# A change to a kernel

A Trainium2 kernel in raw Bass. Each change is traced through the code before it is run; then its result is given, and at the end why.

## The inputs

From the reference program:

~~~python
D_MODEL = 2048
BATCH = 1
SEQ = 256
DEPTH = 1
DEC_BATCH = 8
DEC_SEQ = 4
PAST_LEN = 2048
PAGE_SIZE = 128
LRU_WIDTH = D_MODEL // 2
POOL_WIDTH = D_MODEL - LRU_WIDTH
MIX_WIDTH = LRU_WIDTH + POOL_WIDTH
LRU_HEADS = 8
LRU_HEAD_DIM = LRU_WIDTH // LRU_HEADS
CONV_WIDTH = 4
LRU_C = 8.0
POOL_WINDOWS = (2, 4, 8, 16)
POOL_GROUPS = len(POOL_WINDOWS)
POOL_GROUP_DIM = POOL_WIDTH // POOL_GROUPS
POOL_HIST = max(POOL_WINDOWS) - 1
PEER_HEADS = 8
PEER_NKEYS = 128
PEER_EXPERTS = PEER_NKEYS * PEER_NKEYS
PEER_TOPK = 16
PEER_DKEY = 256
PEER_DHALF = PEER_DKEY // 2
PEER_BLOCK = 128
N_MOD = 6
EPS = 1e-6
kernel_name = 'hymba_rglru_pool_peer_adaln_step'
~~~

The reference program's inputs, by name, type and shape:

~~~text
x_prompt: float32 [1, 256, 2048]
x_sample: float32 [8, 4, 2048]
c_prompt: float32 [1, 2048]
c_sample: float32 [8, 2048]
state_conv: float32 [1, 8, 3, 1024]
state_lru: float32 [1, 8, 1024]
state_pool: float32 [1, 8, 15, 1024]
w_ada: float32 [1, 2048, 12288]
b_ada: float32 [1, 12288]
norm1_g: float32 [1, 2048]
w_in: float32 [1, 2048, 3072]
conv_w: float32 [1, 4, 1024]
conv_b: float32 [1, 1024]
lru_wa: float32 [1, 8, 128, 128]
lru_ba: float32 [1, 8, 128]
lru_wx: float32 [1, 8, 128, 128]
lru_bx: float32 [1, 8, 128]
lru_lambda: float32 [1, 1024]
pool_w: float32 [1, 4, 256, 256]
pool_b: float32 [1, 4, 256]
pool_scale: float32 [1, 1024]
gnorm_lru_g: float32 [1, 1024]
gnorm_pool_g: float32 [1, 1024]
w_out: float32 [1, 2048, 2048]
norm2_g: float32 [1, 2048]
peer_wq: float32 [1, 2048, 2048]
peer_keys: float32 [1, 8, 2, 128, 128]
peer_u: float32 [1, 16384, 2048]
peer_v: float32 [1, 16384, 2048]
final_g: float32 [2048]
~~~

## The kernel

This version passes the check below. Parts that the changes do not touch are left out, as marked.

~~~python
import numpy as np
import concourse.bass as bass
from concourse import mybir
from contextlib import ExitStack, contextmanager
F = mybir.dt.float32
FR = mybir.dt.float32r
I32 = mybir.dt.int32
U32 = mybir.dt.uint32
ALU = mybir.AluOpType
ACT = mybir.ActivationFunctionType
AX = mybir.AxisListType
P = 128
D = 2048
DC = D // P
SEQ = 256
NB, NS = 8, 4
T = SEQ + NB * NS
NC = 1 + NB
LC = 8
CW = 4
# ... lines 21 to 24 left out
CS = CW - 1 + NS
CAT = CW - 1 + SEQ
CL = CAT + NB * CS
XL = CL - (CW - 1)
PS = HIST + NS
PAT = HIST + SEQ
PL = PAT + NB * PS
PAIRS = [(a, TOPK // (a + 1)) for a in range(8)]
NCAND = sum(n for _, n in PAIRS) + 8
TT = 3
TP = TT * P
RAW, SPL = 4, 2
NZ = 24
ORDER = [("ada", m, k) for m in range(2) for k in range(DC)]
_ada = [("ada", m, k) for m in range(2, 5) for k in range(DC)]
ORDER += _ada[:4]
_a = 4
for _b in range(8):
    _n = 3 if _b < 4 else 4
    _zs, _as = [("z", 3 * _b + _j) for _j in range(3)], _ada[_a:_a + _n]
    _a += _n
    ORDER += _zs + _as if _b < 7 else _as + _zs
ORDER += _ada[_a:]
O0 = len(ORDER)
Q0 = O0 + DC
M0 = Q0 + 2 * DC
ZP = NZ + 2 * DC
EG = 8
NG = P // EG
EARLY = (2, 3, 0, 1)
NE = len(EARLY) * EG
ND = NE - 5
# ... lines 57 to 63 stand in the diff
EXPS_AT = (9, 18, 26)
TURN_AT = (12, 21, ND - 1)
GATED = (0, 3, 4, 4, 4)
TCH = 16
NCH = T // TCH
_z = [ORDER.index(("z", n)) for n in range(NZ)]
POOL_AT = [_z[16] + 1 + (c + 1) // 2 for c in range(8)]
LRUW_AT = POOL_AT[7] + 1
# ... lines 72 to 77 stand in the diff
def u_unit(g):
# ... lines 79 to 86 stand in the diff
VOFF, _o = {}, 0
for _n, _w in VCOLS:
    VOFF[_n] = (_o, _w)
    _o += _w
NV = _o
NHIST = LC * NB * (CW - 1) + LC * NB * HIST
class Chain:
    def __init__(self, eng, sem):
        self.eng, self.sem, self.n, self.base = eng, sem, 0, None
# ... lines 96 to 98 left out
    def wait(self):
        self.eng.wait_ge(self.sem, self.n if self.base is None else self.base + (self.n - self.start))
# ... lines 101 to 104 left out
    def loop(self, first, end, per):
        count = end - first
        with self.eng.Fori(first, end) as i:
            self.start = self.n
            self.base = i * per + (self.n - first * per)
# ... lines 110 to 113 left out
def at_least(eng, sem, value):
    if not isinstance(value, int) or value > 0:
        eng.wait_ge(sem, value)
# ... lines 117 to 120 left out
def hybrid_step(nc, w_stream, vecs_d, c_d, hist_d, x_d, lruw_d, poolw_d, keys_d,
                o_y, o_conv, o_lru, o_pool):
    ctx = ExitStack()
    with ctx:
# ... lines 125 to 128 left out
        raw = sb("raw", [P, RAW, 2048])
        w_hi = sb("w_hi", [P, SPL, 2048], FR)
        w_lo = sb("w_lo", [P, SPL, 2048], FR)
# ... lines 132 to 135 left out
        mod = sb("mod", [P, 6, DC, NC])
        scale1 = sb("scale1", [P, DC, NC])
# ... lines 138 to 145 left out
        o_cv = sb("o_cv", [P, LC, NC, CW - 1])
        o_hl = sb("o_hl", [P, LC, NC])
# ... lines 148 to 162 left out
        def bank(b, n=512, at=0):
            return ps[:, b * 512 + at:b * 512 + at + n]
# ... lines 165 to 182 left out
        pcat, ucat = view(pcat_o, LC, PL), view(ucat_o, LC, CL)
        gate, hist = view(gate_o, LC, T), view(gate_o, NHIST)
        xc_f, sB = view(xc_o, LC, CL), view(xc_o, 6, PL)
        ra_f, dd = view(ra_o, LC, CL), view(ra_o, LC, T)
        ii_f, sA = view(ii_o, LC, CL), view(ii_o, LC, PL)
        xc, ra, ii = xc_f[:, :, 0:XL], ra_f[:, :, 0:XL], ii_f[:, :, 0:XL]
# ... lines 189 to 193 left out
        work1 = view(xc_o, DC, T)
        work2 = view(pcat_o, DC, T)
# ... lines 196 to 200 left out
        qT = view(carve(DC * T), DC, T)
# ... lines 202 to 229 left out
        raw_in = [sem(f"raw_in{i}") for i in range(RAW)]
        hi_ready, lo_ready = sem("hi_ready"), sem("lo_ready")
        pe_hi = sem("pe_hi")
        pe_unit = sem("pe_unit")
# ... lines 234 to 240 left out
        lo_pool = sem("lo_pool")
        modT_done, mod_ready = sem("modT_done"), sem("mod_ready")
        bank_free = [sem("bank0_free"), sem("bank1_free")]
        t_ready, ahi_ready, alo_ready = sem("t_ready"), sem("ahi_ready"), sem("alo_ready")
        hist_ready = sem("hist_ready")
        gate_ready = sem("gate_ready")
        states_saved, pool_saved = sem("states_saved"), sem("pool_saved")
# ... lines 248 to 251 left out
        scan_ready, hl_saved = sem("scan_ready"), sem("hl_saved")
# ... lines 253 to 268 left out
        def by_seq(t, start, step):
            return t[:, :, start:start + NB * step].rearrange("p c (b k) -> p c b k", k=step)
        def wait_evacuated(eng, n):
            eng.wait_ge(bank_free[0], n // 2)
            eng.wait_ge(bank_free[1], n // 2)
        block = ctx.enter_context(nc.Block())
        @block.sync
        def _(sp):
# ... lines 277 to 286 stand in the diff
                for k in range(RAW):
                    sp.wait_ge(lo_ready, i * RAW + lows(u0 + k))
                    sp.dma_start(raw[:, k, :], w_stream[i * RAW + (u0 + RAW + k)]).then_inc(raw_in[k], 16)
            sp.wait_ge(states_saved, 2)
            sp.dma_start(o_conv, o_cv[:, :, :, :]).then_inc(out_sem, 16)
            sp.wait_ge(hl_saved, 2)
            sp.dma_start(o_lru, o_hl[:, :, :]).then_inc(out_sem, 16)
            for q in range(NQ):
                c = slice(q * DC // NQ, (q + 1) * DC // NQ)
                sp.wait_ge(out_ready, q + 1)
                sp.dma_start(o_y[:, c], acc[:, c, :]).then_inc(out_sem, 16)
            sp.wait_ge(out_sem, 16 * (2 + NQ))
            sp.wait_ge(pool_saved, 16)
        @block.gpsimd
        def _(pool):
            ch = Chain(pool, pool_steps)
            nc.gpsimd.memset(csplit[:, :].bitcast(F), 0.0).then_inc(consts, 1)
# ... lines 304 to 312 left out
            for c in range(1, DC):
                ch.link(nc.gpsimd.tensor_tensor(work1[:, c, :], x[:, c, :], x[:, c, :], ALU.mult))
                n = nc.gpsimd.tensor_tensor(rstd[:, 1, :], rstd[:, 1, :], work1[:, c, :], ALU.add)
                if c < DC - 1:
                    ch.link(n)
            n.then_inc(sq_ready, 1)
# ... lines 319 to 324 stand in the diff
            nc.gpsimd.memset(pcat[:, :, 0:HIST], 0.0).then_inc(hist_ready, 1)
            for c in range(LC):
                nc.gpsimd.tensor_copy(ucat[:, c, CAT:CL].rearrange("p (b k) -> p b k", k=CS)[:, :, 0:CW - 1],
# ... lines 328 to 341 stand in the diff
                at_least(pool, cidx_used, i)
                for a, n in PAIRS:
                    o = sum(m for b, m in PAIRS if b < a)
                    nc.gpsimd.tensor_tensor(cidx[0:r, :, o:o + n], topf[0:r, :, 0, a:a + 1].to_broadcast([r, HEADS, n]),
# ... lines 346 to 358 stand in the diff
            pair_indices(1)
            lo_units(M0 + LISTS_AT[1], M0 + LISTS_AT[2])
            pair_indices(2)
            lo_units(M0 + LISTS_AT[2], P1)
            def times_gates(i):
                for h in range(4):
                    pool.wait_ge(pairs_ready, i * 4 + (h + 1))
                    g = idT[:, 2, bass.ds(i * 32 + 8 * h, 8)].unsqueeze(2).to_broadcast([P, 8, P])
                    nc.gpsimd.tensor_tensor(one2[:, h], one2[:, h], g, ALU.mult).then_inc(onehots_ready, 1)
            with pool.Fori(0, T // 32) as i:
                times_gates(i)
        @block.scalar
        def _(act):
            ch = Chain(act, act_steps)
# ... lines 373 to 383 stand in the diff
                if u >= SPL:
                    act.wait_ge(pe_hi, u - SPL + 1)
                    low_made(u - SPL)
                nc.scalar.activation(w_hi[:, s % SPL, :], raw[:, s, :], ACT.Copy).then_inc(hi_ready, 1)
            def hi_at(u, slot, u4):
                act.wait_ge(raw_in[slot], u4 * 16 + 16)
                act.wait_ge(pe_hi, u + (1 - SPL))
# ... lines 391 to 397 stand in the diff
                nc.scalar.activation(out, bank(bank_no, T), ACT.Sqrt, bias=epsc[:, :], scale=1.0 / width).then_inc(std_ready, 1)
            hi(0)
            act.wait_ge(in_c, 16)
            csil = view(gate_o + NHIST + DC * NC, DC, NC)
            nc.scalar.activation(csil, c_ap, ACT.Silu).then_inc(csil_ready, 1)
            act.wait_ge(csil_ready, 1)
            act.wait_ge(consts, 5)
            nc.scalar.activation(cpart[:, :, 0:NC], csil, ACT.Copy).then_inc(chi_ready, 1)
            def rows(part, base, bs):
                for b in bs:
                    at_least(act, modT_done, 4 * part + b - 1)
                    nc.scalar.activation(modrow[b % 2], bank(base + b)[0:2 * NC, :], ACT.Copy).then_inc(row_ready, 1)
            def high_quarters(before, between=lambda q: None):
                for q in range(NQ):
                    c = slice(q * DC // NQ, (q + 1) * DC // NQ)
                    act.wait_ge(t_ready, before + q + 1)
                    nc.scalar.activation(act_hi[:, c, :], work2[:, c, :], ACT.Copy).then_inc(ahi_ready, 1)
                    between(q)
            for u in range(2 * DC):
                hi(u + 1)
# ... lines 418 to 421 left out
                if u == DC - 1:
                    act.wait_ge(pe_unit, u + 1)
# ... lines 424 to 426 left out
                if u == 2 * DC - 1:
                    act.wait_ge(pe_unit, u + 1)
# ... lines 429 to 438 left out
            def lru_gate(c):
                act.wait_ge(lru_mm, c + 1)
                nc.scalar.activation(ra[:, c, :], bank(2, XL), ACT.Sigmoid, bias=vec("ba")[:, c:c + 1]).then_inc(act_steps, 1)
                nc.scalar.activation(ii[:, c, :], bank(3, XL), ACT.Sigmoid, bias=vec("bx")[:, c:c + 1]).then_inc(sig_ready, 1)
            def tanh_exp():
                act.wait_ge(loga_ready, 1)
                act.wait_ge(states_saved, 2)
# ... lines 446 to 448 left out
            def gate_gelu():
                wait_evacuated(act, NZ)
                nc.scalar.activation(gate, gate, ACT.Gelu_apprx_tanh).then_inc(gate_ready, 1)
            def multiplier():
                act.wait_ge(var_ready, 1)
                nc.scalar.activation(xc, xc, ACT.Sqrt).then_inc(mult_ready, 1)
# ... lines 455 to 469 left out
            at_unit(TAIL_AT + 6, lambda: group_squares(0, y_lru))
            at_unit(TAIL_AT + 7, lambda: group_squares(1, y_pool))
            at_unit(TAIL_AT + 9, lambda: stats(2, rstd[:, 0, :], D // 2, 2))
            at_unit(TAIL_AT + 9, lambda: stats(3, rstd[:, 1, :], D // 2, 3))
            at_unit(TAIL_AT + 11, lambda: group_high(0, y_lru))
            at_unit(TAIL_AT + 12, lambda: group_high(1, y_pool))
            for u in range(2 * DC, O0):
                if u > 2 * DC + 1:
                    hi(u + 1)
                if u == _z[7]:
                    act.dma_start(poolw, poolw_d).then_inc(in_poolw, 16)
                kind = ORDER[u - 1]
                if kind[0] == "z" and kind[1] >= 16:
                    n = kind[1]
                    act.wait_ge(pe_unit, u)
                    if n == 16:
                        act.wait_ge(hist_ready, 2 + 2 * LC)
                    nc.scalar.activation(gate[:, n - 16, :], bank(n % 2, T), ACT.Copy).then_inc(bank_free[n % 2], 1)
                for back, bs in ((0, (0, 1)), (1, (2, 3))):
                    k = ORDER[u - back]
                    if k[0] == "ada" and k[2] == DC - 1 and u - back >= 2 * DC and u < O0 - 1:
                        act.wait_ge(pe_unit, u - back + 1)
                        rows(k[1], 4, bs)
                for f in extra.get(u, []):
# ... lines 494 to 509 stand in the diff
                r = P if i < TT - 1 else T - (TT - 1) * P
                act.wait_ge(score_mm, i + 1)
                at_least(act, lists_ready, i * 2)
                for b in range(4):
                    n = nc.scalar.activation(sc[0:r, 4 * b:4 * b + 4, :], bank(4 + b)[0:r, :].rearrange("p (a n) -> p a n", n=P),
                                             ACT.Copy)
# ... lines 516 to 520 left out
            def early_gelu(n):
                nc.scalar.activation(gelq[:, n % (2 * EG), :], bank(n % 2, T), ACT.Gelu_apprx_tanh).then_inc(bank_free[n % 2], 1)
            def early_tile(n):
                g, k = EARLY[n // EG], n % EG
                hi(M0 + n + 1)
                act.wait_ge(pe_unit, M0 + n + 1)
# ... lines 527 to 560 left out
            def expert_tiles(hi_of, u, tile, par):
                for k in range(EG):
                    hi_of(k)
                    act.wait_ge(pe_unit, u(k) + 1)
                    nc.scalar.activation(gel[:, k % 2, :], bank(k % 2, T), ACT.Gelu_apprx_tanh).then_inc(bank_free[k % 2], 1)
# ... lines 566 to 572 left out
            for n, count in enumerate(GATED):
# ... lines 574 to 577 left out
                act.wait_ge(pe_unit, M0 + ND + n + 1)
# ... lines 579 to 591 left out
            for g in (1, 2):
                act.wait_ge(pe_unit, v_unit(g))
# ... lines 594 to 611 left out
        def _(dve):
# ... lines 613 to 615 left out
            def lo(u):
                s = u % RAW
                dve.wait_ge(hi_ready, u + 1)
                at_least(dve, pe_unit, u - SPL + 1)
                V.tensor_tensor(w_lo[:, s % SPL, :], raw[:, s, :], w_hi[:, s % SPL, :].bitcast(F), ALU.subtract).then_inc(lo_ready, 1)
            def lo_next(u0, i, per, k):
                n = u0 + k + 1
                s = n % RAW
                dve.wait_ge(hi_ready, i * per + (n + 1))
                dve.wait_ge(pe_unit, i * per + (n - SPL + 1))
                V.tensor_tensor(w_lo[:, s % SPL, :], raw[:, s, :], w_hi[:, s % SPL, :].bitcast(F), ALU.subtract).then_inc(lo_ready, 1)
            def modulate_quarters(out, scale, shift, before, lows_before, normed_too, between):
                def quarter(q):
                    c0, n = q * DC // NQ, DC // NQ
                    o = out[:, c0:c0 + n, :]
                    if normed_too:
                        link(V.tensor_tensor(o, x[:, c0:c0 + n, :], rstd[:, 0, :].unsqueeze(1).to_broadcast([P, n, T]), ALU.mult))
                    os = o[:, :, SEQ:T].rearrange("p c (b t) -> p c b t", t=NS)
                    for c in range(c0, c0 + n):
                        ch.done(V.tensor_scalar(out[:, c, 0:SEQ], out[:, c, 0:SEQ], scale[:, c, 0:1], shift[:, c, 0:1],
                                                ALU.mult, ALU.add))
                    link(V.tensor_tensor(os, os, scale[:, c0:c0 + n, 1:].unsqueeze(3).to_broadcast([P, n, NB, NS]), ALU.mult))
                    V.tensor_tensor(os, os, shift[:, c0:c0 + n, 1:].unsqueeze(3).to_broadcast([P, n, NB, NS]), ALU.add).then_inc(t_ready, 1)
                def low(q):
                    c = slice(q * DC // NQ, (q + 1) * DC // NQ)
                    dve.wait_ge(ahi_ready, before + q + 1)
                    dve.wait_ge(t_ready, before + q + 1)
                    V.tensor_tensor(act_lo[:, c, :], out[:, c, :], act_hi[:, c, :].bitcast(F), ALU.subtract).then_inc(alo_ready, 1)
                quarter(0)
                for q in range(1, NQ):
                    quarter(q)
                    low(q - 1)
                    between(q)
                low(NQ - 1)
                dve.wait_ge(alo_ready, lows_before + NQ)
# ... lines 651 to 653 left out
            lo(0)
            dve.wait_ge(chi_ready, 1)
            csil = view(gate_o + NHIST + DC * NC, DC, NC)
            V.tensor_tensor(cpart[:, :, NC:], csil, cpart[:, :, 0:NC].bitcast(F), ALU.subtract).then_inc(clo_ready, 1)
            dve.wait_ge(in_vecs, 16)
            bias = vec("b_ada").rearrange("p (m c) -> p m c", m=6)
            def mod_part(m, base):
                dve.wait_ge(modT_done, 4 * m + 4)
                mt = bank(base, DC * 2 * NC).rearrange("p (c n) -> p c n", n=2 * NC)
                link(V.tensor_tensor(mod[:, m, :, :], mt[:, :, 0:NC], bias[:, m, :].unsqueeze(2).to_broadcast([P, DC, NC]), ALU.add))
                V.tensor_tensor(mod[:, m, :, :], mod[:, m, :, :], mt[:, :, NC:2 * NC], ALU.add).then_inc(mod_ready, 1)
                if m in (1, 4):
                    dve.wait_ge(mod_ready, m + 1)
                    s, g = (scale1, "norm1") if m == 1 else (scale2, "norm2")
                    link(V.tensor_scalar(s[:, :, :], mod[:, m, :, :], 1.0, None, ALU.add))
                    link(V.tensor_tensor(s[:, :, :], s[:, :, :], vec(g).unsqueeze(2).to_broadcast([P, DC, NC]), ALU.mult))
            for u in range(2 * DC):
                lo(u + 1)
                if u == 12:
                    dve.wait_ge(std_ready, 1)
                    V.reciprocal(rstd[:, 0, :], rstd[:, 0, :]).then_inc(rstd_ready, 1)
                if u == DC + 2:
# ... lines 676 to 682 stand in the diff
                win = WINDOWS[g]
                p = pcat[:, 2 * g:2 * g + 2, :]
                d = dd[:, 2 * g:2 * g + 2, :]
                s = s[:, c0:c0 + 2, :]
                link(V.scalar_tensor_tensor(out=d[:, :, 0:SEQ], in0=s[:, :, HIST:PAT], scalar=1.0 / win,
                                            in1=p[:, :, HIST:PAT], op0=ALU.mult, op1=ALU.subtract))
                ci = vec("cinv")[:, g * HIST:(g + 1) * HIST].unsqueeze(1).to_broadcast([P, 2, HIST])
                link(V.tensor_tensor(fix[:, :, :], s[:, :, HIST:2 * HIST], ci, ALU.mult))
                ch.done(V.tensor_tensor(d[:, :, 0:HIST], fix[:, :, :], p[:, :, HIST:2 * HIST], ALU.subtract))
                for c in range(2):
                    def tail(t):
                        return t[:, c, PAT:PL].rearrange("p (b k) -> p b k", k=PS)[:, :, HIST:]
                    n = V.scalar_tensor_tensor(out=d[:, c, SEQ:T].rearrange("p (b t) -> p b t", t=NS), in0=tail(s),
                                               scalar=1.0 / win, in1=tail(p), op0=ALU.mult, op1=ALU.subtract)
# ... lines 697 to 700 left out
            def sums2():
                wait_evacuated(dve, 8)
                dve.wait_ge(hist_ready, 2 + 2 * LC)
                double(sA, pcat, 0, 0, LC, 1, 1)
# ... lines 705 to 735 left out
            def pool_out(c):
                dve.wait_ge(pool_saved, 16)
# ... lines 738 to 757 left out
            def recurrence_input():
                dve.wait_ge(a_ready, 1)
                link(V.tensor_tensor(xc, ra, ra, ALU.mult))
                V.scalar_tensor_tensor(out=xc, in0=xc, scalar=1.0, in1=tanhs, op0=ALU.add, op1=ALU.mult).then_inc(var_ready, 1)
# ... lines 762 to 768 left out
            def scan(c):
                V.tensor_tensor_scan(xc[:, c, :], ra[:, c, :], ii[:, c, :], 0.0, ALU.mult, ALU.add).then_inc(scan_ready, 1)
            def times_gate():
                dve.wait_ge(scan_ready, LC)
                dve.wait_ge(gate_ready, 1)
                link(V.tensor_tensor(y_lru[:, :, 0:SEQ], xc[:, :, 0:SEQ], gate[:, :, 0:SEQ], ALU.mult))
                V.tensor_tensor(by_seq(y_lru, SEQ, NS), by_seq(xc_f, CAT, CS)[:, :, :, 0:NS], by_seq(gate, SEQ, NS),
# ... lines 776 to 782 left out
            def group_lows():
                dve.wait_ge(t_ready, T2)
                dve.wait_ge(ahi_ready, T2)
                link(V.tensor_tensor(act_lo[:, 0:LC, :], y_lru, act_hi[:, 0:LC, :].bitcast(F), ALU.subtract))
                V.tensor_tensor(act_lo[:, LC:, :], y_pool, act_hi[:, LC:, :].bitcast(F), ALU.subtract).then_inc(alo_ready, 1)
# ... lines 788 to 790 left out
            at_unit(TAIL_AT, recurrence_input)
            at_unit(TAIL_AT + 2, times_multiplier)
            for c in range(LC):
                at_unit(TAIL_AT + 3 + c // 4, lambda c=c: scan(c))
            at_unit(TAIL_AT + 5, times_gate)
            at_unit(TAIL_AT + 10, lambda: group_norm(2, y_lru, "gn_lru", 0))
# ... lines 797 to 803 stand in the diff
                    n = kind[1]
                    dst, start, step = (pcat, PAT, PS) if n < 8 else (ucat, CAT, CS)
                    dve.wait_ge(pe_unit, u)
                    V.tensor_copy(dst[:, n % 8, step - NS:step - NS + SEQ], bank(n % 2, SEQ))
                    V.tensor_copy(dst[:, n % 8, start:start + NB * step].rearrange("p (b k) -> p b k", k=step)[:, :, step - NS:],
                                  bank(n % 2, NB * NS, SEQ).rearrange("p (b t) -> p b t", t=NS)).then_inc(bank_free[n % 2], 1)
                k = ORDER[u - 3]
                if k[0] == "ada" and k[2] == DC - 1 and u - 3 >= 2 * DC:
# ... lines 812 to 815 left out
            def residual(c, src, m):
                xs = x[:, c, SEQ:T].rearrange("p (b t) -> p b t", t=NS)
                V.scalar_tensor_tensor(out=x[:, c, 0:SEQ], in0=src[:, 0:SEQ], scalar=mod[:, m, c, 0:1],
                                       in1=x[:, c, 0:SEQ], op0=ALU.mult, op1=ALU.add)
                tmp = rstd[:, 1, 0:NB * NS].rearrange("p (b t) -> p b t", t=NS)
                link(V.tensor_tensor(tmp, src[:, SEQ:T].rearrange("p (b t) -> p b t", t=NS),
                                     mod[:, m, c, 1:].unsqueeze(2).to_broadcast([P, NB, NS]), ALU.mult))
# ... lines 823 to 826 left out
            dve.wait_ge(hl_saved, 2)
            link(V.memset(rstd[:, 0, :], 0.0))
            with ch.loop(0, DC // 4, 12) as i:
                for k in range(4):
                    lo_next(O0, i, 4, k)
                    dve.wait_ge(pe_unit, i * 4 + (O0 + k + 1))
                    residual(i * 4 + k, bank(k % 2, T), 2).then_inc(bank_free[k % 2], 1)
                    dve.wait_ge(bank_free[k % 2], i * 2 + ((NZ + k) // 2 + 1))
                    add_square(i * 4 + k, work1[:, 0, :])
# ... lines 836 to 847 stand in the diff
                link(V.max(vals[:, 0:8], src))
                ch.done(V.max_index(idx[:, 0:8], vals[:, 0:8], src))
                link(V.match_replace(tmp, vals[:, 0:8], src, -3.0e38))
                link(V.max(vals[:, 8:16], tmp))
                ch.done(V.max_index(idx[:, 8:16], vals[:, 8:16], tmp))
            def route(i, between):
# ... lines 854 to 880 left out
                V.tensor_tensor(best[0:r], best[0:r], gsum[0:r].unsqueeze(2).to_broadcast([r, HEADS, TOPK]), ALU.subtract).then_inc(dif_ready, 1)
# ... lines 882 to 895 left out
            def choice_out(i):
                r = P if i < TT - 1 else T - (TT - 1) * P
                dve.wait_ge(selT_done, i + 1)
                V.tensor_copy(idT[:, :, i * P:i * P + r], bank(2 + i % 2, 3 * r).rearrange("p (j t) -> p j t", j=3)).then_inc(idT_ready, 1)
# ... lines 900 to 931 left out
            def gated_low(t):
                dve.wait_ge(gwhi_ready, t + 1)
                V.tensor_tensor(gw_lo[:, t // EG % 2, t % EG, :], prod[:, t % 2, :],
                                gw_hi[:, t // EG % 2, t % EG, :].bitcast(F), ALU.subtract).then_inc(gw_ready, 1)
            def with_low(t):
                if t >= 2:
                    gated_low(t - 2)
                for b in range(2):
                    dve.wait_ge(bank_free[b], (ZP + 2 * EG + t + 2 - b) // 2)
# ... lines 941 to 953 left out
            def expert_tiles(lo_of, tile, half, par, turn):
                dve.wait_ge(gate_in[par], turn)
                for k in range(EG):
                    lo_of(k)
                    dve.wait_ge(bank_free[k % 2], half + (ZP // 2 + k // 2 + 1))
# ... lines 959 to 962 left out
                    V.tensor_tensor(gw_lo[:, par, k, :], prod[:, k % 2, :], gw_hi[:, par, k, :].bitcast(F),
                                    ALU.subtract).then_inc(gw_ready, 1)
            def add_up(lo_of, unit, units, uses, also=lambda k: None, last=None):
                for b in range(4):
                    dve.wait_ge(vbank_free[b], uses + 1)
                for k in range(EG):
# ... lines 969 to 971 left out
                    for h in range(2):
                        c = 2 * k + h
                        if h == 1:
                            dve.wait_ge(pe_unit, unit + (k + 1))
                        V.tensor_tensor(acc[:, c, :], acc[:, c, :], bank(2 + c % 4, T), ALU.add).then_inc(vbank_free[c % 4], 1)
# ... lines 977 to 991 left out
            with dve.Fori(0, (NG - 4) // 2) as i:
                for j in range(2):
                    g = 4 + j
                    expert_tiles(lambda k: lo_next(u_unit(g), i, 4 * EG, k), i * (2 * EG) + g * EG, i * EG + g * EG // 2,
                                 j, i * 16 + 48)
                    add_up(lambda k: lo_next(v_unit(g - 1), i, 4 * EG, k), i * (4 * EG) + v_unit(g - 1),
# ... lines 998 to 1005 left out
            add_up(lo_after(v_unit(g)), v_unit(g), g * EG, g * DC // 4, last=finish)
# ... lines 1007 to 1009 left out
                n = V.scalar_tensor_tensor(out=acc[:, c, :], in0=x[:, c, :], scalar=vec("final")[:, c:c + 1],
                                           in1=rstd[:, 0, :], op0=ALU.mult, op1=ALU.mult)
                if c % (DC // NQ) == DC // NQ - 1:
                    n.then_inc(out_ready, 1)
        @block.tensor
        def _(pe):
# ... lines 1016 to 1031 stand in the diff
                        pe.wait_ge(alo_ready, quarters + c // (DC // NQ) + 1)
# ... lines 1033 to 1039 stand in the diff
                n.then_inc(pe_unit, 1)
            def sums(n, src, chunks, b):
                pe.wait_ge(sq_ready, n)
                for c in range(chunks):
                    i = mm(bank(b, T), ones[:, :], src[:, c, :], start=c == 0, stop=c == chunks - 1)
                i.then_inc(stat_ready, 1)
            pe.wait_ge(consts, 5)
            pe.wait_ge(clo_ready, 1)
            def ada_unit(u, slot, m, k, base, first=False, last=False):
                hi_there(u)
                if first and m in (2, 3, 4):
                    before = 0 if m == 2 else m - 1
                    pe.wait_ge(row_ready, 4 * before + 4)
                    pe.wait_ge(mod_ready, before + 1)
                for w, there in ((w_hi, None), (w_lo, lo_there)):
                    if there:
                        there(u)
                    for b in range(4):
                        n = mm(bank(base + b), csplit[:, k * 2 * NC:k * 2 * NC + P], w[:, slot % SPL, b * 512:(b + 1) * 512],
                               start=first and not there, stop=last and there is not None)
                    if not there:
                        n.then_inc(pe_hi, 1)
                n.then_inc(pe_unit, 1)
            def turn_rows(m, base, bs):
                for b in bs:
                    pe.wait_ge(row_ready, 4 * m + b + 1)
                    for c in range(4):
                        n = nc.tensor.transpose(bank(base, 2 * NC, (4 * b + c) * 2 * NC),
                                                modrow[b % 2][:, c * P:(c + 1) * P], ident[0:2 * NC, 0:2 * NC])
                    n.then_inc(modT_done, 1)
            for u in range(2 * DC):
                m, k = u // DC, u % DC
                ada_unit(u, u, m, k, 4 * (1 - m), k == 0, k == DC - 1)
                if u == 10:
                    sums(1, rstd[:, 1:2, :], 1, 2)
                if u == DC:
                    turn_rows(0, 4, (0, 1))
                if u == DC + 1:
                    turn_rows(0, 4, (2, 3))
            turn_rows(1, 0, range(4))
            def projections(first, count, before):
# ... lines 1081 to 1087 stand in the diff
                pe.wait_ge(d_ready, g + 1)
                if c >= 2:
                    pe.wait_ge(ypool_ready, c - 1)
                for h in range(2):
                    n = mm(bank(2 + c % 2, T), poolw[:, g, h, j * P:(j + 1) * P], dd[:, 2 * g + h, :], start=h == 0, stop=h == 1)
                n.then_inc(pool_mm, 1)
            def lru_mm_of(c):
# ... lines 1095 to 1099 left out
                mm(bank(2, XL), lruw[:, 0, c, :], xc[:, c, :], start=True, stop=True)
                mm(bank(3, XL), lruw[:, 1, c, :], xc[:, c, :], start=True, stop=True).then_inc(lru_mm, 1)
            extra = {}
            extra[TAIL_AT + 7] = [lambda: sums(2, ysq, LC, 2)]
            extra[TAIL_AT + 8] = [lambda: sums(3, ysq[:, LC:, :], LC, 3)]
# ... lines 1105 to 1107 left out
            for u in range(2 * DC, O0):
                kind = ORDER[u]
                if kind[0] == "ada":
                    ada_unit(u, u, kind[1], kind[2], 4, kind[2] == 0, kind[2] == DC - 1)
                else:
                    if kind[1] == 0:
                        pe.wait_ge(alo_ready, L1)
                    at_least(pe, bank_free[kind[1] % 2], kind[1] // 2)
                    project(u, u, kind[1] % 2)
                for back, bs in ((1, (0, 1)), (2, (2, 3))):
                    k = ORDER[u - back]
                    if k[0] == "ada" and k[2] == DC - 1 and u - back >= 2 * DC:
                        turn_rows(k[1], 4, bs)
                for f in extra.get(u, []):
                    f()
# ... lines 1123 to 1140 stand in the diff
            def scores(t):
                r = P if t < TT - 1 else T - (TT - 1) * P
                at_least(pe, score_copied, t)
                for j in range(DC):
                    n = mm(bank(4 + j // 4, P, j % 4 * P)[0:r, :], qT[:, j, t * P:t * P + r], keysT[:, j, :], start=True, stop=True)
                n.then_inc(score_mm, 1)
            def transposes(t):
# ... lines 1148 to 1152 left out
                for j in range(3):
                    n = nc.tensor.transpose(bank(2 + t % 2, r, j * r), sel[0:r, j, :], ident[0:r, 0:r])
                n.then_inc(selT_done, 1)
            scores(0)
            def early_product(n):
                pe.wait_ge(bank_free[n % 2], (ZP + n) // 2)
                project(M0 + n, M0 + n, n % 2, late=n >= ND)
            for n in range(ND):
# ... lines 1161 to 1179 left out
            def first_product(unit, half):
                for k in range(EG):
                    pe.wait_ge(bank_free[k % 2], half + (ZP // 2 + k // 2))
                    project(unit + k, k, k % 2, late=True)
            def second_product(unit, tiles, par, uses):
                pe.wait_ge(gw_ready, tiles + EG)
                for k in range(EG):
# ... lines 1187 to 1197 left out
                    for h in range(2):
                        b = (2 * k + h) % 4
                        for e in range(EG):
                            w = slice(e * 2 * P + h * P, e * 2 * P + (h + 1) * P)
                            n = mm(bank(2 + b, T), w_lo[:, s, w], gw_hi[:, par, e, :], start=False, stop=e == EG - 1)
                        n.then_inc(vhalf_done if h == 0 else pe_unit, 1)
            for g in range(3):
                second_product(v_unit(g), g * EG, g % 2, g * DC // 4)
            with pe.Fori(0, (NG - 4) // 2) as i:
# ... lines 1207 to 1213 left out
            sums(5, prod[:, 1:2, :], 1, 6)
def kernel(**inputs):
    import concourse.bacc as _bacc
    from concourse.bass_utils import run_bass_kernel_spmd as _run
    a = {k: np.asarray(v) for k, v in inputs.items()}
    def cols(v):
        v = v.reshape(-1, v.shape[-1] // P, P)
        return v.transpose(2, 0, 1).reshape(P, -1)
    def proj(w, order):
        n = w.shape[1] // P
        return w.reshape(DC, P, n, P).transpose(2, 1, 0, 3).reshape(n, P, 2048)[order]
    u = a["peer_u"][0].reshape(P, P, DC, P).transpose(1, 3, 2, 0).reshape(NG, EG, P, 2048)
# ... lines 1226 to 1233 stand in the diff
    w_stream = np.concatenate(parts + [v[NG - 1]])
    tokens = np.concatenate([a["x_prompt"][0], a["x_sample"].reshape(NB * NS, D)])
    x_d = tokens.reshape(T, DC, P).transpose(2, 1, 0)
    c_d = np.concatenate([a["c_prompt"], a["c_sample"]]).reshape(NC, DC, P).transpose(2, 1, 0)
    hist_d = np.concatenate([a["state_conv"][0].reshape(NB, CW - 1, LC, P).transpose(3, 2, 0, 1).reshape(P, -1),
                             a["state_pool"][0].reshape(NB, HIST, LC, P).transpose(3, 2, 0, 1).reshape(P, -1)], axis=1)
    h0 = a["state_lru"][0].reshape(NB, LC, P).transpose(2, 1, 0).reshape(P, -1)
    cinv = np.array([[1.0 / min(t + 1, w) for t in range(HIST)] for w in WINDOWS], np.float32).reshape(1, -1)
    table = {"b_ada": cols(a["b_ada"]), "norm1": cols(a["norm1_g"]), "norm2": cols(a["norm2_g"]),
             "final": cols(a["final_g"]), "gn_lru": cols(a["gnorm_lru_g"]), "gn_pool": cols(a["gnorm_pool_g"]),
             "conv_w": cols(a["conv_w"][0]), "conv_b": cols(a["conv_b"]), "ba": cols(a["lru_ba"].reshape(1, -1)),
             "bx": cols(a["lru_bx"].reshape(1, -1)), "lam": cols(a["lru_lambda"]), "pool_b": cols(a["pool_b"].reshape(1, -1)),
             "pool_s": cols(a["pool_scale"]), "cinv": np.repeat(cinv, P, axis=0), "h0": h0}
    vecs_d = np.concatenate([table[n] for n, _ in VCOLS], axis=1)
    lruw_d = np.stack([a["lru_wa"][0], a["lru_wx"][0]]).transpose(2, 0, 1, 3)
    poolw_d = a["pool_w"][0].reshape(4, 2, P, 2 * P).transpose(2, 0, 1, 3)
    keys_d = a["peer_keys"][0].reshape(DC, P, P).transpose(2, 0, 1)
    nc = _bacc.Bacc("TRN2", target_bir_lowering=False, num_devices=1)
    arrays, args = {}, []
    for name, v_ in (("w_stream", w_stream), ("vecs", vecs_d), ("c", c_d), ("hist", hist_d), ("x", x_d),
                     ("lruw", lruw_d), ("poolw", poolw_d), ("keys", keys_d)):
        v_ = np.ascontiguousarray(v_)
# ... lines 1256 to 1269 left out
~~~

## The check

Each version is built for the chip and then run in the instruction-level simulator with its race detector on. The run must end, and the outputs must be finite and agree with the reference within bounds. A version can fail by a data race, a semaphore race, a deadlock, NaN or inf, wrong values, a read of memory that it has not written, or a refusal by the build. The simulator fills memory that was never written with NaN and refuses most reads of bytes that still belong to an earlier tile.

## Change 1, to the kernel above

~~~diff
--- before.py
+++ after.py
@@ -57,7 +57,9 @@
 V0 = M0 + NE
 B0 = V0 + 3 * EG
 NU = V0 + 2 * P - NE
-P0, P1 = M0 + 1, M0 + ND
+QORDER = [("a", 0), ("a", 1), ("a", 2), ("q", 0), ("q", 1), ("q", 2), ("q", 3), ("a", 3)]
+for _n in range(4, DC):
+    QORDER += [("q", _n), ("a", _n)]
 SCORES_AT = (None, 0, 9)
 ROWS_AT = (None, 6, 15)
 LISTS_AT = (6, 15, 22)
@@ -72,6 +74,9 @@
 CONV_AT = [_z[16] - 1 + c for c in range(8)]
 LRU_AT = [LRUW_AT + 2 + (5 * c) // 4 for c in range(8)]
 TAIL_AT = _z[23] + 1
+P0, P1 = M0 + 1, M0 + ND
+POOLED = ([2 * DC + 1, 2 * DC + 2, 2 * DC + 3] + [u for u in range(_z[7], TAIL_AT) if ORDER[u][0] == "ada" and ORDER[u][2] % 4 == 2]
+          + list(range(TAIL_AT + 1, O0, 2)) + [Q0 + 1, Q0 + 2, Q0 + 3] + list(range(P0, P1)))
 NQ = 4
 T1, T2, T3 = NQ, NQ + 2, 2 * NQ + 2
 L1, L2, L3 = NQ, NQ + 1, 2 * NQ + 1
@@ -79,8 +84,15 @@
     return M0 + EARLY.index(g) * EG if g in EARLY else B0 + 2 * EG * (g - 4)
 def v_unit(g):
     return V0 + EG * g if g < 3 else B0 + EG + 2 * EG * (g - 3) if g < NG - 1 else NU - EG
+def pool_lows(u):
+    return sum(1 for v in POOLED if v <= u)
 def lows(u):
-    return u + 1 - (P1 - P0 if u >= P1 else 0)
+    return u + 1 - pool_lows(u)
+def wait_low(eng, lo_pool, lo_ready, u, moved=0):
+    if u in POOLED:
+        eng.wait_ge(lo_pool, pool_lows(u))
+    else:
+        eng.wait_ge(lo_ready, moved + lows(u))
 VCOLS = [("b_ada", 96), ("norm1", DC), ("norm2", DC), ("final", DC), ("gn_lru", LC), ("gn_pool", LC),
          ("conv_w", CW * LC), ("conv_b", LC), ("ba", LC), ("bx", LC), ("lam", LC), ("pool_b", LC),
          ("pool_s", LC), ("cinv", 4 * HIST), ("h0", LC * NB)]
@@ -277,10 +289,7 @@
             for u in range(RAW):
                 sp.dma_start(raw[:, u, :], w_stream[u]).then_inc(raw_in[u], 16)
             for u in range(RAW, V0 + RAW):
-                if P0 <= u - RAW < P1:
-                    sp.wait_ge(lo_pool, u - RAW - P0 + 1)
-                else:
-                    sp.wait_ge(lo_ready, lows(u - RAW))
+                wait_low(sp, lo_pool, lo_ready, u - RAW)
                 sp.dma_start(raw[:, u % RAW, :], w_stream[u]).then_inc(raw_in[u % RAW], 16)
             u0 = V0
             with sp.Fori(0, (NU - u0) // RAW - 1) as i:
@@ -319,6 +328,15 @@
             pool.wait_ge(rstd_ready, 1)
             nc.gpsimd.tensor_tensor(work2, x[:, :, :], rstd[:, 0, :].unsqueeze(1).to_broadcast([P, DC, T]),
                                     ALU.mult).then_inc(normed_ready, 1)
+            def lo_units(first, end):
+                for u in range(first, end):
+                    if u in POOLED:
+                        s = u % RAW
+                        pool.wait_ge(hi_ready, u + 1)
+                        pool.wait_ge(pe_unit, u - SPL + 1)
+                        nc.gpsimd.tensor_tensor(w_lo[:, s % SPL, :], raw[:, s, :], w_hi[:, s % SPL, :].bitcast(F),
+                                                ALU.subtract).then_inc(lo_pool, 1)
+            lo_units(2 * DC, 2 * DC + 4)
             pool.wait_ge(in_hist, 16)
             pool.wait_ge(alo_ready, L1)
             nc.gpsimd.memset(ucat[:, :, 0:CW - 1], 0.0).then_inc(hist_ready, 1)
@@ -328,14 +346,23 @@
                                       hist_conv[:, c]).then_inc(hist_ready, 1)
                 nc.gpsimd.tensor_copy(pcat[:, c, PAT:PL].rearrange("p (b k) -> p b k", k=PS)[:, :, 0:HIST],
                                       hist_pool[:, c]).then_inc(hist_ready, 1)
-            wait_evacuated(pool, 16)
-            pool.wait_ge(hist_ready, 2 + 2 * LC)
-            pool.dma_start(o_pool, pcat).then_inc(pool_saved, 16)
-            nc.gpsimd.tensor_copy(o_cv[:, :, 0, :], ucat[:, :, SEQ:SEQ + CW - 1]).then_inc(states_saved, 1)
-            nc.gpsimd.tensor_copy(o_cv[:, :, 1:, :], by_seq(ucat, CAT, CS)[:, :, :, NS:]).then_inc(states_saved, 1)
-            pool.wait_ge(scan_ready, LC)
-            nc.gpsimd.tensor_copy(o_hl[:, :, 0], xc[:, :, SEQ - 1]).then_inc(hl_saved, 1)
-            nc.gpsimd.tensor_copy(o_hl[:, :, 1:], by_seq(xc_f, CAT, CS)[:, :, :, NS - 1]).then_inc(hl_saved, 1)
+            def new_states():
+                wait_evacuated(pool, 16)
+                pool.wait_ge(hist_ready, 2 + 2 * LC)
+                pool.dma_start(o_pool, pcat).then_inc(pool_saved, 16)
+                nc.gpsimd.tensor_copy(o_cv[:, :, 0, :], ucat[:, :, SEQ:SEQ + CW - 1]).then_inc(states_saved, 1)
+                nc.gpsimd.tensor_copy(o_cv[:, :, 1:, :], by_seq(ucat, CAT, CS)[:, :, :, NS:]).then_inc(states_saved, 1)
+            def new_lru_state():
+                pool.wait_ge(scan_ready, LC)
+                nc.gpsimd.tensor_copy(o_hl[:, :, 0], xc[:, :, SEQ - 1]).then_inc(hl_saved, 1)
+                nc.gpsimd.tensor_copy(o_hl[:, :, 1:], by_seq(xc_f, CAT, CS)[:, :, :, NS - 1]).then_inc(hl_saved, 1)
+            for u in range(2 * DC + 4, O0):
+                lo_units(u, u + 1)
+                if u == _z[15] + 1:
+                    new_states()
+                if u == TAIL_AT + 5:
+                    new_lru_state()
+            lo_units(Q0, Q0 + 4)
             def pair_indices(i):
                 r = P if i < TT - 1 else T - (TT - 1) * P
                 pool.wait_ge(lists_ready, i * 2 + 2)
@@ -346,13 +373,6 @@
                                             topf[0:r, :, 1, 0:n], ALU.add).then_inc(cidx_ready, 1)
                 nc.gpsimd.tensor_tensor(cidx[0:r, :, NCAND - 8:], topf[0:r, :, 0, 8:TOPK],
                                         topf[0:r, :, 1, 0:1].to_broadcast([r, HEADS, 8]), ALU.add).then_inc(cidx_ready, 1)
-            def lo_units(first, end):
-                for u in range(first, end):
-                    s = u % RAW
-                    pool.wait_ge(hi_ready, u + 1)
-                    pool.wait_ge(pe_unit, u - SPL + 1)
-                    nc.gpsimd.tensor_tensor(w_lo[:, s % SPL, :], raw[:, s, :], w_hi[:, s % SPL, :].bitcast(F),
-                                            ALU.subtract).then_inc(lo_pool, 1)
             lo_units(P0, M0 + LISTS_AT[0])
             pair_indices(0)
             lo_units(M0 + LISTS_AT[0], M0 + LISTS_AT[1])
@@ -373,11 +393,11 @@
             act.dma_start(c_ap := view(gate_o + NHIST, DC, NC), c_d).then_inc(in_c, 16)
             act.dma_start(vecs[:, :], vecs_d).then_inc(in_vecs, 16)
             act.dma_start(x[:, :, :], x_d).then_inc(in_x, 16)
-            def low_made(u, i=0, per=0):
-                if P0 <= u < P1 and isinstance(i, int):
-                    act.wait_ge(lo_pool, u - P0 + 1)
+            def low_made(u, moved=0):
+                if isinstance(moved, int):
+                    wait_low(act, lo_pool, lo_ready, u)
                 else:
-                    act.wait_ge(lo_ready, i * per + lows(u))
+                    act.wait_ge(lo_ready, moved + lows(u))
             def hi(u):
                 s = u % RAW
                 act.wait_ge(raw_in[s], 16 * (u // RAW + 1))
@@ -391,7 +411,7 @@
                 nc.scalar.activation(w_hi[:, slot % SPL, :], raw[:, slot, :], ACT.Copy).then_inc(hi_ready, 1)
             def hi_next(u0, i, per, k):
                 n = u0 + k + 1
-                low_made(n - SPL, i, per)
+                low_made(n - SPL, i * per)
                 hi_at(i * per + n, n % RAW, i * (per // RAW) + n // RAW)
             def stats(n, out, width, bank_no):
                 act.wait_ge(stat_ready, n)
@@ -494,16 +514,21 @@
                     f()
             act.wait_ge(pe_unit, O0)
             rows(4, 4, range(4))
+            low_made(O0 - 1)
             with act.Fori(0, DC // 4) as i:
                 for k in range(4):
                     hi_next(O0, i, 4, k)
+            hi(Q0 + 1)
             stats(4, rstd[:, 0, :], D, 2)
-            high_quarters(T2)
+            hi(Q0 + 2)
+            high_quarters(T2, lambda q: hi(Q0 + 3) if q == 1 else None)
             act.wait_ge(alo_ready, L3)
             act.dma_start(keysT, keys_d).then_inc(in_keys, 16)
-            with act.Fori(0, 2 * DC // 4) as i:
+            for u in range(Q0 + 3, Q0 + 8):
+                hi(u + 1)
+            with act.Fori(0, 2 * DC // 4 - 2) as i:
                 for k in range(4):
-                    hi_next(Q0, i, 4, k)
+                    hi_next(Q0 + 8, i, 4, k)
             act.wait_ge(pe_unit, M0)
             rows(5, 4, range(4))
             def score_rows(i):
@@ -676,7 +701,7 @@
                     mod_part(0, 4)
             mod_part(1, 0)
             dve.wait_ge(normed_ready, 1)
-            modulate_quarters(work2, scale1, mod[:, 0], 0, 0, False, lambda q: lo(2 * DC + q) if q < 3 else None)
+            modulate_quarters(work2, scale1, mod[:, 0], 0, 0, False, lambda q: None)
             def double(dst, src, d0, s0, n, by, fr):
                 link(V.tensor_tensor(dst[:, d0:d0 + n, fr:PL], src[:, s0:s0 + n, fr:PL], src[:, s0:s0 + n, fr - by:PL - by], ALU.add))
             def pooled(g, s, c0):
@@ -797,7 +822,7 @@
             at_unit(TAIL_AT + 11, lambda: group_norm(3, y_pool, "gn_pool", 1))
             at_unit(TAIL_AT + 13, group_lows)
             for u in range(2 * DC, O0):
-                if u > 2 * DC + 1:
+                if u + 1 not in POOLED:
                     lo(u + 1)
                 kind = ORDER[u - 1]
                 if kind[0] == "z" and kind[1] < 16:
@@ -836,12 +861,18 @@
             V.tensor_copy(work1[:, 1, :], rstd[:, 0, :]).then_inc(sq_ready, 1)
             inv_std(4, rstd[:, 0, :])
             modulate_quarters(work2, scale2, mod[:, 3], T2, L2, True, lambda q: None)
-            with dve.Fori(0, 2 * DC // 4) as i:
+            for u in range(Q0 + 3, Q0 + 8):
+                lo(u + 1)
+                kind, n = QORDER[u - Q0 - 1]
+                if kind == "q":
+                    dve.wait_ge(pe_unit, u)
+                    V.tensor_copy(qT[:, n, :], bank(n % 2, T)).then_inc(bank_free[n % 2], 1)
+            with dve.Fori(0, 2 * DC // 4 - 2) as i:
                 for k in range(4):
-                    lo_next(Q0, i, 4, k)
+                    lo_next(Q0 + 8, i, 4, k)
                     if k % 2:
-                        dve.wait_ge(pe_unit, i * 4 + (Q0 + k))
-                        V.tensor_copy(qT[:, i * 2 + k // 2, 0:T], bank(k // 2, T)).then_inc(bank_free[k // 2], 1)
+                        dve.wait_ge(pe_unit, i * 4 + (Q0 + 8 + k))
+                        V.tensor_copy(qT[:, i * 2 + (4 + k // 2), :], bank(k // 2, T)).then_inc(bank_free[k // 2], 1)
             mod_part(5, 2)
             pos50 = iota[:, 0:NCAND]
             def top16(src, tmp, vals, idx):
@@ -1016,16 +1047,14 @@
             mm = nc.tensor.matmul
             def hi_there(u):
                 pe.wait_ge(hi_ready, u + 1)
-            def lo_there(u, late=False):
+            def lo_there(u, late=False, moved=0):
                 if late:
-                    pe.wait_ge(lo_ready, u + (1 - (P1 - P0)))
-                elif isinstance(u, int) and P0 <= u < P1:
-                    pe.wait_ge(lo_pool, u - P0 + 1)
+                    pe.wait_ge(lo_ready, u + (1 - len(POOLED)))
                 else:
-                    pe.wait_ge(lo_ready, u + 1)
-            def project(u, slot, b, quarters=None, late=False):
+                    wait_low(pe, lo_pool, lo_ready, u, moved)
+            def project(u, slot, b, quarters=None, late=False, moved=0):
                 s = slot % SPL
-                hi_there(u)
+                hi_there(u + moved)
                 for c in range(DC):
                     w = slice(c * P, (c + 1) * P)
                     if quarters is not None and c % (DC // NQ) == 0:
@@ -1033,7 +1062,7 @@
                     mm(bank(b, T), w_hi[:, s, w], act_hi[:, c, :], start=c == 0, stop=False)
                     n = mm(bank(b, T), w_hi[:, s, w], act_lo[:, c, :], start=False, stop=False)
                 n.then_inc(pe_hi, 1)
-                lo_there(u, late)
+                lo_there(u, late, moved)
                 for c in range(DC):
                     w = slice(c * P, (c + 1) * P)
                     n = mm(bank(b, T), w_lo[:, s, w], act_hi[:, c, :], start=False, stop=c == DC - 1)
@@ -1081,7 +1110,7 @@
                 with pe.Fori(0, count // 4) as i:
                     for k in range(4):
                         pe.wait_ge(bank_free[k % 2], i * 2 + (before // 2 + k // 2))
-                        project(i * 4 + (first + k), k, k % 2)
+                        project(first + k, k, k % 2, moved=i * 4)
             def pool_mm_of(c):
                 g, j = c // 2, c % 2
                 pe.wait_ge(in_poolw, 16)
@@ -1123,18 +1152,15 @@
             turn_rows(4, 4, range(4))
             pe.wait_ge(alo_ready, L2)
             projections(O0, DC, NZ)
-            sums(4, work1[:, 1:2, :], 1, 2)
-            def queries(i, k, quarters=None, first=False, last=False):
-                pe.wait_ge(bank_free[k], i + (NZ + DC) // 2)
-                project(i * 4 + (Q0 + 2 * k), 2 * k, k, quarters)
-                ada_unit(i * 4 + (Q0 + 2 * k + 1), 2 * k + 1, 5, i * 2 + k, 4, first, last)
-            queries(0, 0, L2, first=True)
-            queries(0, 1)
-            for i in range(1, DC // 2 - 1):
-                queries(i, 0)
-                queries(i, 1)
-            queries(DC // 2 - 1, 0)
-            queries(DC // 2 - 1, 1, last=True)
+            for u in range(Q0, M0):
+                kind, n = QORDER[u - Q0]
+                if kind == "q":
+                    pe.wait_ge(bank_free[n % 2], (NZ + DC + n) // 2)
+                    project(u, u, n % 2, L2 if n == 0 else None)
+                else:
+                    ada_unit(u, u, 5, n, 4, n == 0, n == DC - 1)
+                if u == Q0:
+                    sums(4, work1[:, 1:2, :], 1, 2)
             turn_rows(5, 2, range(4))
             wait_evacuated(pe, ZP)
             pe.wait_ge(in_keys, 16)
@@ -1226,8 +1252,9 @@
     v = a["peer_v"][0].reshape(P, NG, EG, EG, 2 * P).transpose(1, 3, 0, 2, 4).reshape(NG, EG, P, 2048)
     ada = a["w_ada"][0].reshape(DC, P, 6, 2048).transpose(2, 0, 1, 3)
     z = proj(a["w_in"][0], list(range(16, 24)) + list(range(16)))
+    q = proj(a["peer_wq"][0], list(range(DC)))
     parts = [np.stack([ada[k[1], k[2]] if k[0] == "ada" else z[k[1]] for k in ORDER]),
-             proj(a["w_out"][0], list(range(DC))), np.stack([proj(a["peer_wq"][0], list(range(DC))), ada[5]], axis=1).reshape(2 * DC, P, 2048)]
+             proj(a["w_out"][0], list(range(DC))), np.stack([q[n] if kind == "q" else ada[5, n] for kind, n in QORDER])]
     parts += [u[g] for g in EARLY] + [v[0], v[1], v[2]]
     for g in range(len(EARLY), NG):
         parts += [u[g], v[g - 1]]
~~~

### Trace

1. The hunks, in order.
- Constants: adds `QORDER` (32 entries); moves `P0, P1` after `TAIL_AT`; adds `POOLED`, `pool_lows`, a new `lows`, and `wait_low`.
- SP: the refill wait goes through `wait_low`.
- Pool: `lo_units` moves up and is filtered by `POOLED`; state saves become functions inside a unit loop; `lo_units(Q0, Q0+4)` is added.
- ACT: `low_made(u, moved)`; `low_made(O0-1)` before the w_out loop; `hi(Q0+1..Q0+3)` around stats and quarters; `hi` up to Q0+8; a loop of 6 trips.
- DVE: lows in the first modulate are removed; the unit loop is filtered; query units Q0+4..Q0+8 are unrolled, then 6 trips.
- PE: `lo_there`, `project` with `moved`; queries are unrolled by `QORDER`. Host: the stream follows `QORDER`.

2. Numbers. `ORDER` has 32 + 48 + 24 = 104 entries, so O0=104, Q0=120, M0=152, NE=32, ND=27, P0=153, P1=179. The _ada list gives 4, then per block 3 z with 3 ada (b<4) or 4 ada (b≥4): 4+12+16=32, leaving 16 at the end. Block b<4 starts at 36+6b, so z0..2 are 36..38, z3..5 are 42..44, z6..8 are 48..50, z9..11 are 54..56. Blocks 4..6 start at 60, 67, 74: z12..14 at 60..62, z15..17 at 67..69, z18..20 at 74..76. Block 7 starts at 81 with four ada first, so z21..23 are 85..87. TAIL_AT=88, and the tail ada are 88..103.

3. `POOLED`: 33, 34, 35; then ada units in [49,88) with k%4==2. The ada index a has k=a%16, and a = 4 + 3b + j at 39+6b+j for b<4: b=2 has a=10..12 at 51..53; b=3 has a=13..15 at 57..59. Blocks 4, 5, 6 have a=16..19 at 63..66, 20..23 at 70..73, 24..27 at 77..80; block 7 has 28..31 at 81..84. So a=10, 14, 18, 22, 26, 30 give 51, 58, 65, 72, 79, 83. Then 89, 91, …, 103 (8 units), 121, 122, 123, and 153..178 (26). The list is sorted with no duplicates; length 3+6+8+3+26=46.

4. Does each unit have exactly one low producer? DVE: `lo(0)`, then `lo(1)..lo(32)` in the first loop. Units 33..35 are no longer made in modulate; Pool's `lo_units(32,36)` makes them. The DVE loop u=32..103 makes u+1 in 33..104 unless POOLED; 104 is not POOLED and was made this way before. `lo_next(O0,…)` makes 105..120. Then 121..123 are Pool's, and the unrolled range u=123..127 makes 124..128. The six-trip loop makes 129..152. Next `lo(153)` is POOLED. Pool: 33..35, u=36..103 filtered, 121..123, 153..178. Every unit is made once.

5. Highs. Previously ACT made hi(0), hi(1..32), and in the loop u>33 gives hi(35..104); 33 and 34 lie in left-out early lines. These are unchanged. `hi_next(O0)` makes 105..120; then 121, 122, 123 and 124..128; the loop 129..152. Complete.

6. Counts in loops. `hi_next(O0,i,4,k)`: n=105+k, `low_made(n-2, i*4)`, a wait on lo_ready of i*4+lows(103+k). For k=0, i=0: pool_lows(103)=17, lows(103)=87. But 103 is POOLED, so this count is reached by unit 102; for i=0 it does not cover 103's low. `low_made(O0-1)` ahead waits lo_pool≥17, closing that. For i=1: n-2=107 needs lo_ready=107+1-17=91=4+87. Fine. In the next loop n=129+k, u=127+k: lows = 128+k−20=108+k; trip 5 k=3 is unit 150 with 131, correct. If `moved` is a register expression it takes the second branch, as intended. PE `projections`: first=104+k, wait_low with 104+k not POOLED, moved+lows. `hi_there(u+moved)` is right. Is `moved=0` in unrolled calls integer? Yes.

7. Late counts: `lo_there(late)` waits u+1−46. For early products n≥27, u=179: lows is 180−46=134. Right. SP's loop uses lows(u0+k), all past 179, with 46. DVE's `lo_next` and `lo` signal only. No other fixed lo_ready constants are printed.

8. Could two engines incrementing separate counters let w_lo slots race? Slot s%2. The low of u waits pe_unit≥u−1, meaning unit u−2 has finished reading. For unit 33 pooled on slot 1, pe_unit≥32. hi(u) overwrites the w_hi slot after pe_hi≥u−1 and low u−2. `hi(u)` waits `low_made(u-2)`, through wait_low. Same-slot lows from DVE and Pool are both ordered through pe_unit. Raw slot: SP waits each u−RAW low. Are skipped lo_ready values safe? lo_ready comes only from DVE in order, lo_pool only from Pool in order. Sound.

9. Does moving lows cause a deadlock? Pool's `lo_units(32,36)` comes after normed_ready. Pool 33 needs hi(34 count) and pe_unit≥32; ada units 32..35 on PE read nothing of the normalisation, and besides their highs and lows they wait row_ready and mod_ready for m=2: before=0, row_ready≥4, mod_ready≥1. Bank 4 is first written in unit 32. Pool 35 needs pe_unit≥34, meaning units 32 and 33 done. hi(35) on ACT comes in its loop at u=34; hi(33), hi(34) stand in ACT before it, with high_quarters in left-out lines. ACT's quarters need DVE t_ready, which needs normed_ready, already incremented. DVE is free of lows there. No cycle. Pool then waits alo_ready≥L1, which DVE sets without Pool. Good.

10. Pool's state saves. At u=68 after `lo_units(68)`: `wait_evacuated(16)` needs z0..z15, z15 at 67; DVE evacuates at u=68. By then Pool has made 65 and next owes 72. DVE's pool_out waits pool_saved and ACT's tanh_exp waits states_saved 2; these run at left-out units. If DVE or ACT blocked on them at u≤68, would z15's evacuation be reached? POOL_AT starts at z16+1=69 or later, `LRUW_AT` follows, so these lie after. hist_ready for the first DVE use, sums2 at wait 8, precedes and needs Pool past unit 35 only: Pool's unit 51 lies after history copies. ACT n==16 waits hist_ready 18; fine.

11. `new_lru_state` at u=93, after making 93: waits scan_ready 8. DVE scans at TAIL+3 and +4, i.e. u=91, 92, possibly ahead of its low of the same iteration or after. DVE at 92 makes lo(93)? It is POOLED; it skips. Scan needs ACT multiplier, gated by var_ready at TAIL. Pool made 89, 91, 93 before blocking, so PE reaches unit 93 finished; PE unit 94 low is by DVE at u=93. Pool next owes 95. DVE at 92 does not need 95: no cycle. DVE's lows up to 92 require pe_unit 91, available. Pool 93 needs hi(93) from ACT at u=92 and pe_unit≥92, needing DVE's lows through 91 only: lo(92) occurs at u=91, waiting pe_unit≥91, needing units 89, 90. Available before scans of 91 or so. ACT's multiplier, at 89, needs DVE var_ready at 88. Closes.

12. Transition to Q. Pool's 121 waits hi_ready 122 and pe_unit≥120. ACT's hi(121) needs pe_hi≥120 and low 119. PE unit 120 is `("a",0)`: row_ready≥4*4+4=20, mod_ready≥5, and bank 4 first. rows(4) precede on ACT. Is bank 4's transposed data (turn_rows(4,4)) read by mod_part(4) before? mod_ready≥5 closes. Then sums(4) at Q0 waits sq_ready 4, writes bank 2, following residuals. DVE posts it without needing query lows. ACT stats(4) follows after hi(121). hi(122) needs pe_hi≥121, low 120 (DVE) and raw. hi(123) after quarter 1 needs pe_hi≥122 and low 121 (Pool): PE unit 121 is ada, no act dependence. Quarters 2, 3 then follow. Unit 123 is q0, with quarter waits; hi(124) comes after alo_ready L3 and needs pe_hi 123, low 122. Pool low 123 needs pe_unit≥122. No wait on q0's act_lo.

13. Query evacuation: DVE u=123: lo(124) waits hi 125... hi(124) and pe_unit≥123. kind index u−Q0−1=2 is ("a",2); skip. u=124: lo(125) waits pe_unit≥124, then q0, pe_unit≥124: unit 123 done. u=125..127: q1, q2, q3 at units 124..126. Loop: k=1 is pe_unit≥129, unit 128, QORDER[8]=("q",4), bank 0; k=3 unit 130, q5, bank 1. The last trip k=3, i=5: unit 150, qT[15]. PE bank wait for n=2: 60/2... (24+16+2)//2=21, q0's evacuation added: 20+1. q1 needs 20. lo(126) at u=125 waits pe_unit 125: q1. PE unit 126 (q3) waits 21 on bank 1, q1's evacuation at u=125 after lo(126), so no cycle. q2 at unit 125 needs q0's evacuation at u=124 and low 125. Good.

14. Does bank 2 conflict: sums(4) bank 2 read by ACT; turn_rows(5,2) much later. Banks 4..7 ada while DVE reads 0, 1. In the qT target, `0:T` dropping is equal. On Pool, two SBUF tensor operands without PSUM are legal. Host stack gives QORDER order for each; 32 slabs.

15. GpSimd lows against act_hi or work buffers: none shared. Riskiest is the `lo_ready` register wait after POOLED unit 103, closed by `low_made(O0 - 1)`. SP's refill at 121..123 uses wait_low for each. PE low of 103 uses lo_pool 17, unit 104 lo_ready 88: 105−17. The counts agree, and the forecast is that the check is passed, with residual doubt on left-out lines.

Verdict before the run: it passes the check (chance of passing: 80 in 100).

### Result

The version passed the check.

## Why change 1 passed

A near version failed with a data race:

~~~text
RaceCondition: Single-core race (core 0)
WRITE(w_hi) without proper synchronization with prior op READ(w_hi) which is DVE instruction #305, but this WRITE is only synchronized with DVE instructions through #302.
Prior Instruction I-3238 : DVE TensorTensor wait:S[pe_unit]>=R[DVE_tmp_3128] out=[dt.float32r@w_lo_set+2048:[[4096, 128], [1, 2048]]] in=[dt.float32@raw_set+6144:[[8192, 128], [1, 2048]], dt.float32@w_hi_set+2048:[[4096, 128], [1, 2048]]] op=AluOpType.subtract  update:S[lo_ready]++1
[cut]
~~~

From that version to this one:

~~~diff
--- before.py
+++ after.py
@@ -395,5 +395,8 @@
             act.dma_start(x[:, :, :], x_d).then_inc(in_x, 16)
             def low_made(u, moved=0):
-                wait_low(act, lo_pool, lo_ready, u, moved)
+                if isinstance(moved, int):
+                    wait_low(act, lo_pool, lo_ready, u)
+                else:
+                    act.wait_ge(lo_ready, moved + lows(u))
             def hi(u):
                 s = u % RAW
@@ -512,4 +515,5 @@
             act.wait_ge(pe_unit, O0)
             rows(4, 4, range(4))
+            low_made(O0 - 1)
             with act.Fori(0, DC // 4) as i:
                 for k in range(4):
~~~

The weakest place is ACT's w_out loop. For `k=0`, `hi_next(O0, i, 4, k)` needs the low of unit 103+4i, because `hi_at` overwrites the `w_hi` slot which that low reads. Unit 103 is in `POOLED`; units 107, 111 and 115 are DVE's. One wait in the loop body runs on all four trips.

`act.wait_ge(lo_ready, moved + lows(u))` asks for 87+4i. That is 91 for unit 107, which is right, but 87 on the first trip is already met by unit 102. `low_made(O0 - 1)` ahead of the loop waits `lo_pool`≥17 and covers unit 103.

The near version called `wait_low(act, lo_pool, lo_ready, u, moved)`. With u=103, `if u in POOLED` chose `lo_pool`≥17 when the code was built, for every trip. From the second trip this no longer waited for DVE's low. The message fits: the DVE subtract reads `raw_set+6144` (raw slot 3) and `w_hi_set+2048` (slot 1), the slots of units 107, 111 and 115, and the write is ordered only through #302. The unnamed writer is likely ACT's copy into `w_hi`.

The rule comes from the code: a membership test made while building cannot follow a loop register.

On a chip. No chip run of this version is shown, and a pass in the simulator leaves that open.

The trace in hindsight. The forecast was right. Step 6 decided it, with its 87 and 91; the near version's race confirms that the later trips need the `lo_ready` wait, while no run shown lacks only `low_made(O0 - 1)`.

Step 12 is false: "row_ready≥4*4+4=20, mod_ready≥5". `ada_unit` waits there only for `m in (2, 3, 4)`, and unit 120 has m=5, so "mod_ready≥5 closes" names a wait that is absent. The order against `mod_part(4)` likely runs through DVE's w_out lows and evacuations; its call is in left-out lines.

Step 11 is false in "DVE's lows through 91": 91 is in `POOLED`, so DVE's last is 90. The conclusion stands.

Step 9 is false in "Bank 4 is first written in unit 32": units 0 to 15 write banks 4 to 7, since `ada_unit` gets the base `4 * (1 - m)`. The waits it names, `row_ready`≥4 and `mod_ready`≥1, guard that reuse, so its conclusion stands.

Step 4 is false in "Units 33..35 are no longer made in modulate": `between(q)` ran for q = 1 to 3 and the old lambda acted for q < 3, so only 33 and 34 were made there, and the DVE unit loop made 35. Its count of the new version stands.

Steps 9, 10 and 11 rested on left-out ACT and DVE lines; the pass settles those doubts, and that of step 12, for the simulator.

To carry over. When units of one stream are split between two producers with separate semaphores, check every wait inside a register loop: which producer was chosen at build time, and whether it is right for the first trip and for the later ones. A first trip that belongs to the other producer needs its own wait before the loop, unless a wait already passed there covers it.
